# A change to a kernel

A Trainium2 kernel in raw Bass. Each change is traced through the code before it is run; then its result is given, and at the end why.

## The inputs

From the reference program:

~~~python
D_MODEL = 2048
BATCH = 1
SEQ = 512
DEPTH = 1
DEC_BATCH = 8
DEC_SEQ = 4
PAST_LEN = 1024
PAGE_SIZE = 128
HEAD_DIM = 128
N_HEADS = D_MODEL // HEAD_DIM
N_KV_HEADS = N_HEADS // 4
GROUP = N_HEADS // N_KV_HEADS
Q_DIM = N_HEADS * HEAD_DIM
KV_DIM = N_KV_HEADS * HEAD_DIM
QKV_DIM = Q_DIM + 2 * KV_DIM
D_FF = 4 * D_MODEL
N_MIXERS = 2
N_FOX_LAYERS = (DEPTH + 1) // 2
FOX_Q_BLOCK = 128
MOBA_BLOCK = 256
MOBA_TOPK = 3
MOBA_Q_BLOCK = 32
FGATE_BIAS = 3.0
RMS_EPS = 1e-6
F32 = jnp.float32
kernel_name = "fox_moba_hybrid_decode_step"
_drawn_inputs = setup_inputs
def setup_inputs(seed: int = 0) -> dict:
    key = jax.random.key(seed)
    ks = jax.random.split(key, 20)
    n_pages = PAST_LEN // PAGE_SIZE
    n_used = DEC_BATCH * n_pages
    n_pool = n_used + n_used // 4
    nrm = jax.random.normal
    x_prompt = nrm(ks[0], (BATCH, SEQ, D_MODEL), F32)
    x_sample = nrm(ks[1], (DEC_BATCH, DEC_SEQ, D_MODEL), F32)
    cache_k = nrm(ks[2], (DEPTH, n_pool, PAGE_SIZE, N_KV_HEADS, HEAD_DIM), F32)
    cache_v = nrm(ks[3], (DEPTH, n_pool, PAGE_SIZE, N_KV_HEADS, HEAD_DIM), F32)
    cache_logf = jax.nn.log_sigmoid(FGATE_BIAS + nrm(ks[4], (N_FOX_LAYERS, n_pool, PAGE_SIZE, N_HEADS), F32))
    page_table = jax.random.permutation(ks[5], n_pool)[:n_used].reshape(DEC_BATCH, n_pages).astype(jnp.int32)
    attn_norm = 1.0 + 0.02 * nrm(ks[6], (DEPTH, D_MODEL), F32)
    w_qkv = nrm(ks[7], (DEPTH, D_MODEL, QKV_DIM), F32) * D_MODEL ** -0.5
    q_norm = 1.0 + 0.02 * nrm(ks[8], (DEPTH, HEAD_DIM), F32)
    k_norm = 1.0 + 0.02 * nrm(ks[9], (DEPTH, HEAD_DIM), F32)
    w_fgate = nrm(ks[10], (N_FOX_LAYERS, D_MODEL, N_HEADS), F32) * D_MODEL ** -0.5
    b_fgate = FGATE_BIAS + 0.1 * nrm(ks[11], (N_FOX_LAYERS, N_HEADS), F32)
    w_o = nrm(ks[12], (DEPTH, Q_DIM, D_MODEL), F32) * Q_DIM ** -0.5
    mlp_norm = 1.0 + 0.02 * nrm(ks[13], (DEPTH, D_MODEL), F32)
    w_up = nrm(ks[14], (DEPTH, D_MODEL, D_FF), F32) * D_MODEL ** -0.5
    w_down = nrm(ks[15], (DEPTH, D_FF, D_MODEL), F32) * D_FF ** -0.5
    return {"x_prompt": x_prompt, "x_sample": x_sample, "cache_k": cache_k, "cache_v": cache_v,
            "cache_logf": cache_logf, "page_table": page_table, "attn_norm": attn_norm, "w_qkv": w_qkv,
            "q_norm": q_norm, "k_norm": k_norm, "w_fgate": w_fgate, "b_fgate": b_fgate, "w_o": w_o,
            "mlp_norm": mlp_norm, "w_up": w_up, "w_down": w_down}
def setup_inputs(seed=0):
    import zlib
    import numpy as np
    out = dict(_drawn_inputs(seed))
    spreads = {}
    factors = {'attn_norm': 2.779, 'q_norm': 8.0, 'mlp_norm': 3.134}
    for name, (base, spread) in spreads.items():
        noise = np.random.default_rng([zlib.crc32(name.encode()), seed]).standard_normal(out[name].shape)
        drawn = base * np.exp(spread * noise) if base else spread * noise
        out[name] = __import__('jax').numpy.asarray(drawn.astype(out[name].dtype))
    for name, factor in factors.items():
        out[name] = (out[name] * factor).astype(out[name].dtype)
    return out
~~~

## The kernel

This version passes the check below. Parts that the changes do not touch are left out, as marked.

~~~python
from contextlib import ExitStack
import concourse.bass as bass
from concourse import mybir
F32 = mybir.dt.float32
F32R = mybir.dt.float32r
I32 = mybir.dt.int32
ACT = mybir.ActivationFunctionType
ALU = mybir.AluOpType
AX = mybir.AxisListType
P = 128
BIG = 1.0e30
def fox_layer(nc, x_prompt, x_sample, cache_k, cache_v, cache_logf, page_table, attn_norm, w_qkv, q_norm,
              k_norm, w_fgate, b_fgate, w_o, mlp_norm, w_up, w_down,
              y_prompt, y_sample, nk_prompt, nv_prompt, nf_prompt, nk_sample, nv_sample, nf_sample):
    _, SEQ, D = x_prompt.shape
    NB, DS, _ = x_sample.shape
    _, NPOOL, PAGE, NKV, HD = cache_k.shape
    NH = cache_logf.shape[3]
# ... lines 19 to 21 left out
    NS = NB * DS
    T = SEQ + NS
    HALF = T // 2
    QT = SEQ // P
    TT = QT + 1
    KC = D // P
    UC = 8
    FB = UC
    NBLK = DFF // P // FB
    KVC = NKV * HD
# ... lines 32 to 34 left out
    R = 32
    RQ = GRP * DS
    assert PAGE == P and HD == P and SEQ == 4 * P and HALF * 4 <= 2048 and NPG == 8 and KC == 2 * UC
    assert NH == 16 and GRP == 4 and NB == 8 and NKV * R == P and NPG * NH == P
    with ExitStack() as ctx:
# ... lines 40 to 43 left out
        def at(name, shape, dt, offset=None):
            n = 4
            for s in shape[1:]:
                n *= s
            if offset is None:
                offset = top[0]
                top[0] += -(-n // 64) * 64
            return nc.alloc_sbuf_tensor_at(name, shape, dt, offset=offset), offset, offset + n
        xT, _, _ = at("xT", [P, KC, T], F32)
        act_hi, act_at, _ = at("act_hi", [P, KC, T], F32R)
        act_lo, _, act_end = at("act_lo", [P, KC, T], F32R)
        kq, kq_at, _ = at("kq", [P, NKV + NH, T], F32)
        vT, vT_at, _ = at("vT", [P, NKV, T], F32)
        w_raw, _, _ = at("w_raw", [P, 4, UC, P], F32)
        w_hi, _, _ = at("w_hi", [P, 2, UC, P], F32R)
        w_lo, _, _ = at("w_lo", [P, 2, UC, P], F32R)
        tmp_a, tmp_a_at, _ = at("tmp_a", [P, 2, T], F32)
        tmp_b, tmp_b_at, _ = at("tmp_b", [P, 2, T], F32)
        tmp_c, tmp_c_at, _ = at("tmp_c", [P, 2, T], F32)
        ident, _, _ = at("ident", [P, P], F32)
        ones, _, _ = at("ones", [P, P], F32)
        tri, _, _ = at("tri", [P, P], F32)
        earlier, _, _ = at("earlier", [P, P], F32)
        causal, _, _ = at("causal", [P, P], F32)
        expand, _, _ = at("expand", [NH, P], F32)
        own, _, _ = at("own", [P, NB, NB], F32)
        tok_sel, _, _ = at("tok_sel", [P, DS], F32)
        tok_mask, _, _ = at("tok_mask", [P, DS], F32)
        eps_t, _, _ = at("eps_t", [P, 1], F32)
        g_attn, _, _ = at("g_attn", [P, KC], F32)
        g_mlp, _, _ = at("g_mlp", [P, KC], F32)
        g_kq, _, _ = at("g_kq", [P, NKV + NH], F32)
        g_qk1, _, _ = at("g_qk1", [P, 2], F32)
        bf, _, _ = at("bf", [NH, 1], F32)
        pages, _, _ = at("pages", [1, NB * NPG], I32)
        tokc, _, _ = at("tokc", [P, TT + QT, NH], F32)
        nmax, _, _ = at("nmax", [P, 2, QT], F32)
        rsum, _, _ = at("rsum", [P, 2, QT], F32)
        rinv, _, _ = at("rinv", [P, 2, QT], F32)
        pg_off, _, _ = at("pg_off", [P, NB], F32)
        new_sum, _, _ = at("new_sum", [P, NB, DS], F32)
        new_key, _, _ = at("new_key", [P, NB, DS], F32)
        new_q, _, _ = at("new_q", [P, NB], F32)
        s_ckn, _, _ = at("s_ckn", [P, 2, DS], F32)
        s_cq, _, _ = at("s_cq", [P, 2, 1], F32)
        s_nmax, _, _ = at("s_nmax", [P, 2, 1], F32)
        s_nbias, _, _ = at("s_nbias", [P, 2, 1], F32)
        s_rsum, _, _ = at("s_rsum", [P, 2, 1], F32)
        s_rinv, _, _ = at("s_rinv", [P, 2, 1], F32)
        p_new, _, _ = at("p_new", [P, NS], F32)
        p_newT, _, _ = at("p_newT", [NS, P], F32)
        s_outr, _, _ = at("s_outr", [P, P], F32)
        k_pack, _, _ = at("k_pack", [P, 2, NKV, DS], F32)
        q_pack, _, end = at("q_pack", [P, 2, NKV, R], F32)
        assert end <= nc.sbuf_usable_end, (end, nc.sbuf_usable_end)
        x_tok, _, e = at("x_tok", [P, TT, D], F32, act_at)
        assert e <= act_end
        u_hi, _, e = at("u_hi", [P, FB, T], F32R, kq_at)
        u_lo, _, e = at("u_lo", [P, FB, T], F32R, e)
        fz, _, _ = at("fz", [NH, 2, T], F32, tmp_a_at)
        fe, _, _ = at("fe", [NH, 2, T], F32, tmp_b_at)
        lfT, _, o = at("lfT", [NH, T], F32, tmp_c_at)
# ... lines 106 to 113 stand in the diff
        q_st, _, o = at("q_st", [P, 2, SEQ], F32, o)
        v_st, _, o = at("v_st", [P, QT, P], F32, o)
        assert o <= act_end
        v_page, _, o = at("v_page", [P, 2, NPG, KVC], F32, scr)
        kcT, _, o = at("kcT", [P, 2, NKV, 4 * P], F32, o)
        sprob, _, o = at("sprob", [P, 2, PAST + NS], F32, o)
        assert o <= act_end
        k_page, _, o = at("k_page", [P, 4, KVC], F32, vT_at)
        assert o <= vT_at + 4 * NKV * T
        c_dec, _, o = at("c_dec", [P, 2, PAST], F32, tmp_a_at)
        assert o <= tmp_c_at
        spT, _, _ = at("spT", [P, NPG, P], F32, tmp_c_at)
        lf_page, _, _ = at("lf_page", [P, NB * NPG, NH], F32, kq_at + 4 * T * (NKV + NH - 4))
        c_pg, _, _ = at("c_pg", [P, NB, PAGE], F32, kq_at + 4 * T * (NKV + NH - 2))
        ps = ctx.enter_context(nc.psum_tensor("ps", [P, 8, 512], F32))
# ... lines 129 to 134 stand in the diff
            return ps[0:rows, 2 * slot:2 * slot + 2, 0:HALF]
        const_made = sem("const_made")
        const_loaded = sem("const_loaded")
        gains_made = sem("gains_made")
        sel_made = sem("sel_made")
        pages_loaded = sem("pages_loaded")
# ... lines 141 to 157 left out
        acc_free = [sem("acc_free0"), sem("acc_free1")]
# ... lines 159 to 162 left out
        c_stored = sem("c_stored")
# ... lines 164 to 166 left out
        head_done = sem("head_done")
        v_evac = sem("v_evac")
        lf_loaded = sem("lf_loaded")
        kv_turned = sem("kv_turned")
        vtok_made = sem("vtok_made")
        ktok_made = sem("ktok_made")
        kv_stored = sem("kv_stored")
# ... lines 174 to 181 left out
        c_loaded = [sem("c_loaded0"), sem("c_loaded1")]
# ... lines 183 to 185 left out
        max_made = sem("max_made")
# ... lines 187 to 228 left out
        U_V, U_K, U_Q, U_O, U_M = 2, 10, 18, 50, 82
        T_V, T_K, T_Q, T_O, T_M = 1, 5, 9, 25, 41
        BLK_U, BLK_T = 32, 24
        assert U_M + BLK_U * NBLK == 338
        w_f_v = w_fgate[0].rearrange("(k p) n -> p k n", p=P)
        w_qkv_v = w_qkv[0].rearrange("(k p) n -> p k n", p=P)
# ... lines 235 to 239 left out
        def _(sp):
            def load_unit(i, k, src):
                if not isinstance(i, int) or 4 * i + k >= 4:
                    sp.wait_ge(w_lo_made, 4 * i + (k - 3))
                sp.dma_start(w_raw[:, k % 4, :, 0:src.shape[2]], src).then_inc(w_loaded[k % 4], 16)
            def cols(view, half, col):
                return view[:, half * UC:(half + 1) * UC, col:col + P] if isinstance(col, int) else \
                    view[:, half * UC:(half + 1) * UC, bass.ds(col, P)]
            gw = D // 4
            for n in range(4):
                sp.dma_start(x_tok[:, 0:QT, n * gw:(n + 1) * gw],
                             x_prompt[0].rearrange("(t p) d -> p t d", p=P)[:, :, n * gw:(n + 1) * gw]
                             ).then_inc(x_loaded[n], 16)
# ... lines 253 to 268 stand in the diff
                for half in range(2):
                    u = U_V + 2 * n + half
                    load_unit(u // 4, u % 4, cols(w_qkv_v, half, D + KVC + n * P))
            for n in range(NKV):
                for half in range(2):
                    u = U_K + 2 * n + half
                    load_unit(u // 4, u % 4, cols(w_qkv_v, half, D + n * P))
                if n == 0:
                    sp.wait_ge(f_chain, 5)
                    sp.dma_start(c_rows, cT[:, 0:SEQ]).then_inc(c_stored, 16)
            with sp.Fori(0, NH // 2) as i:
                for k in range(4):
                    load_unit(i + (U_Q + k) // 4, (U_Q + k) % 4, cols(w_qkv_v, k % 2, i * (2 * P) + (k // 2) * P))
# ... lines 282 to 287 stand in the diff
            sp.wait_ge(vtok_made, 2 * NKV)
            sp.dma_start(nv_prompt[0, 0].rearrange("(t p) g d -> p t (g d)", p=P), v_tok[:, 0:QT, :]).then_inc(kv_stored, 16)
            sp.dma_start(nv_sample[0].rearrange("b i g d -> (b i) (g d)"), v_tok[0:NS, QT, :]).then_inc(kv_stored, 16)
# ... lines 291 to 304 stand in the diff
                    load_c_row(i, k)
            sp.wait_ge(pages_loaded, 16)
            kp = cache_k[0].rearrange("n p g d -> n p (g d)")
            vp = cache_v[0].rearrange("n p g d -> n p (g d)")
            def page_numbers(i, k, ps_):
                return [sp.value_load(pages[0:1, bass.ds((2 * i + k) * NPG + p, 1)] if not isinstance(i, int) else
                                      pages[0:1, (2 * i + k) * NPG + p:(2 * i + k) * NPG + p + 1],
                                      min_val=0, max_val=NPOOL - 1) for p in ps_]
            def load_v(k, p, reg):
                sp.dma_start(v_page[:, k, p, :], vp[bass.ds(reg, 1)].rearrange("o p f -> p (o f)")
                             ).then_inc(vpage_loaded[k], 16)
            def load_pages(i, k, late):
                regs = page_numbers(i, k, range(NPG))
                for p in range(NPG):
                    if not (isinstance(i, int) and 2 * i + k == 0 and p < 4):
                        sp.wait_ge(k_turned, (2 * i + k) * NPG + (p - 3))
                    sp.dma_start(k_page[:, p % 4, :], kp[bass.ds(regs[p], 1)].rearrange("o p f -> p (o f)")
# ... lines 322 to 326 left out
                    if p == 4 and isinstance(i, int) and 2 * i + k == 0:
                        sp.wait_ge(out_evac, NH)
# ... lines 329 to 364 left out
            for c in range(KC):
# ... lines 366 to 369 left out
                sp.dma_start(y_sample.rearrange("b i d -> (b i) d")[:, c * P:(c + 1) * P],
                             x_tok[0:NS, QT, c * P:(c + 1) * P]).then_inc(y_stored, 16)
            sp.wait_ge(y_stored, 32 * KC)
            sp.wait_ge(kv_stored, 64)
            sp.wait_ge(lf_stored, 32)
        @block.gpsimd
        def _(pool):
            nc.gpsimd.memset(ident[:], 0.0).then_inc(const_made, 1)
# ... lines 378 to 388 left out
            nc.gpsimd.affine_select(out=own[:], in_=ones[:, 0:NB * NB].rearrange("p (a b) -> p a b", a=NB),
                                    compare_op=ALU.is_equal, fill=0.0, base=0,
                                    pattern=[[1, NB], [-1, NB]], channel_multiplier=0).then_inc(const_made, 1)
            nc.gpsimd.affine_select(out=expand[:].rearrange("p (g h i) -> p g h i", g=NKV, i=DS),
                                    in_=ones[0:NH, :].rearrange("p (g h i) -> p g h i", g=NKV, i=DS),
# ... lines 394 to 402 left out
            for d in range(1, NPG):
                pool.wait_ge(const_made, n_const)
                nc.gpsimd.affine_select(out=earlier[:], in_=earlier[:], compare_op=ALU.not_equal, fill=1.0,
                                        base=d * NH, pattern=[[-1, P]], channel_multiplier=1
                                        ).then_inc(const_made, 1)
                n_const += 1
            pool.dma_start(pages[:], page_table.rearrange("(o b) n -> o (b n)", o=1)).then_inc(pages_loaded, 16)
# ... lines 410 to 416 stand in the diff
                            for p in range(NPG)]
                    for p in range(NPG):
                        pool.dma_start(lf_page[:, bass.ds(i * NPG + p, 1), :],
                                       cache_logf[0, bass.ds(regs[p], 1)].rearrange("o p h -> p o h")
                                       ).then_inc(lf_loaded, 16)
            def add_squares(c0):
                for c in range(3, KC, 2):
                    pool.wait_ge(sq_made, c0 + c + 1)
                    if c > 3:
                        pool.wait_ge(sq_added_pool, (c0 // KC) * 7 + (c - 3) // 2)
                    nc.gpsimd.tensor_tensor(tmp_c[:, 1, :], tmp_c[:, 1, :], tmp_b[:, 1, :], ALU.add
                                            ).then_inc(sq_added_pool, 1)
            def lo_of_chunks(n0):
                for c in range(1, KC, 2):
# ... lines 431 to 440 stand in the diff
                               ).then_inc(c_cached, 16)
# ... lines 442 to 448 stand in the diff
                                      if not isinstance(i, int) else kq[:, 4 * i + k + NKV, 0:SEQ]).then_inc(q_staged, 1)
                if later:
                    pool.wait_ge(max_made, 16 * i + 4 * (k - 1))
                pool.wait_ge(c_loaded[k % 2], 32 * i + 16 * (k // 2) + 16)
                nc.gpsimd.tensor_tensor(c_diag[:, k % 2], c_row[:, k % 2].rearrange("p (t s) -> p t s", s=P),
                                        causal[:].unsqueeze(1).to_broadcast([P, QT, P]), ALU.add
                                        ).then_inc(cdiag_made, 1)
                if k == 3:
                    if not isinstance(i, int) or i >= 1:
                        pool.wait_ge(pv_done, 4 * i)
                    nc.gpsimd.tensor_copy(v_st[:], v_tok[:, 0:QT, bass.ds(i * P, P)] if not isinstance(i, int)
                                          else v_tok[:, 0:QT, i * P:(i + 1) * P]).then_inc(v_staged, 1)
            for k in range(4):
                stage(0, k)
            with pool.Fori(1, NKV) as i:
# ... lines 464 to 467 left out
            def pack(i, k):
                c0 = SEQ + 2 * DS * i + DS * k
                if not isinstance(i, int):
                    pool.wait_ge(new_scored, 2 * i + (k - 1))
                src = kq[:, NKV:NKV + NH, c0:c0 + DS] if isinstance(i, int) else kq[:, NKV:NKV + NH, bass.ds(c0, DS)]
                nc.gpsimd.tensor_copy(q_pack[:, k, :, 0:RQ].rearrange("p g (h i) -> p g h i", i=DS),
                                      src.rearrange("p (g h) i -> p g h i", g=NKV))
                nc.gpsimd.tensor_copy(k_pack[:, k], kq[:, 0:NKV, c0:c0 + DS] if isinstance(i, int) else
                                      kq[:, 0:NKV, bass.ds(c0, DS)]).then_inc(q_packed, 1)
# ... lines 477 to 492 left out
        def _(act):
            def split(i, k):
# ... lines 495 to 497 left out
                nc.scalar.copy(w_hi[:, k % 2], w_raw[:, k % 4]).then_inc(w_hi_made, 1)
# ... lines 499 to 510 left out
            def hi_of_chunks(n0):
                for c in range(KC):
                    act.wait_ge(scaled, n0 + c + 1)
                    nc.scalar.copy(act_hi[:, c, :], tmp_a[:, c % 2, :]).then_inc(act_hi_made, 1)
# ... lines 515 to 522 left out
            nc.scalar.copy(halves(fz[:, 0, :]), acc(0, NH)).then_inc(acc_free[0], 1)
# ... lines 524 to 527 left out
            def v_tile(i, k):
# ... lines 529 to 533 left out
                nc.scalar.copy(halves(vT[:, 2 * i + k, :]), acc(t % 2)).then_inc(acc_free[t % 2], 1)
# ... lines 535 to 543 left out
            def kq_tile(i, k, u0, t0, m0):
                u, t, m = u0 + 2 * k, t0 + k, m0 + k
                first = isinstance(i, int) and m + 2 * i == 0
                split(i + (u + 2) // 4, (u + 2) % 4)
                if not first:
                    head_root(2 * i + m - 1)
                split(i + (u + 3) // 4, (u + 3) % 4)
                act.wait_ge(unit_used, 4 * i + u + 2)
                if not (isinstance(i, int) and m + 2 * i < 2):
                    act.wait_ge(head_done, 2 * i + m - 1)
                elif first:
                    act.wait_ge(f_chain, 5)
                nc.scalar.copy(halves(tmp_a[:, m % 2, :]), acc(t % 2))
                nc.scalar.activation(halves(tmp_b[:, m % 2, :]), acc(t % 2), ACT.Square).then_inc(acc_free[t % 2], 1)
            for i in range(NKV // 2):
                for k in range(2):
                    kq_tile(i, k, U_K, T_K, 0)
# ... lines 561 to 572 stand in the diff
                    act.wait_ge(score_done, 16 * i + 4 * k + t + 1)
                    if t == 0 and not isinstance(i, int):
                        act.wait_ge(p_turned, 4 * i + (k - 3))
                    bias = tokc[:, TT + t, bass.ds(4 * i + k, 1)] if not isinstance(i, int) else \
                        tokc[:, TT + t, 4 * i + k:4 * i + k + 1]
                    nc.scalar.activation(probs[:, k, t, 0:w], ps[:, t, 0:w], ACT.Identity, bias=bias, scale=SCALE
                                         ).then_inc(logit_made, 1)
            def exps(i, k):
                if not isinstance(i, int) or 4 * i + k >= 2:
                    act.wait_ge(rinv_made, 4 * i + (k - 1))
                for t in range(QT):
                    w = (t + 1) * P
                    act.wait_ge(max_made, 16 * i + 4 * k + t + 1)
# ... lines 586 to 588 left out
            def take_pT(i, k):
                act.wait_ge(p_turned, 4 * i + k + 1)
                if not isinstance(i, int) or 4 * i + k >= 2:
                    act.wait_ge(pv_done, 4 * i + (k - 1))
                nc.scalar.copy(pT[:, k % 2, 0:4 * P], ps[:, 4, :]).then_inc(pT_act, 1)
            def take_out(i, k):
                act.wait_ge(pv_done, 4 * i + k + 1)
# ... lines 596 to 605 stand in the diff
                    take_out(0, k - 3)
            with act.Fori(1, NKV) as i:
                for k in range(4):
                    logits(i, k)
# ... lines 610 to 617 left out
            def take_kT(i, k, p):
# ... lines 619 to 621 left out
                nc.scalar.copy(kcT[:, p // 4, :, (p % 4) * P:(p % 4 + 1) * P],
# ... lines 623 to 629 left out
            def take_spT(i, k):
# ... lines 631 to 633 left out
                nc.scalar.copy(spT[:].rearrange("p n r -> p (n r)"), psf[:, 5 * 512:7 * 512]).then_inc(spT_made, 1)
# ... lines 635 to 652 left out
            act.wait_ge(s_out, NB)
            for c in range(KC):
                nc.scalar.copy(act_hi[:, c, :], kq[:, NKV + c, :]).then_inc(mix_hi, 1)
            def o_tile(i, k, start):
# ... lines 657 to 659 left out
                act.wait_ge(acc_free[t % 2], i + t // 2 + 1)
                if not start:
                    (act.wait_ge(sq_added_dve, 6 + i) if k == 0 else act.wait_ge(sq_added_pool, 6 + i))
                src = xT[:, 2 * i + k, :] if isinstance(i, int) else \
# ... lines 664 to 673 left out
            def up_tile(j, i, k):
# ... lines 675 to 678 left out
                nc.scalar.activation(halves(tmp_a[:, k, :]), acc(t % 2), ACT.Relu).then_inc(acc_free[t % 2], 1)
# ... lines 680 to 704 left out
        def _(dve):
# ... lines 706 to 712 left out
            for c in range(KC + 1):
                if c < KC:
                    dve.wait_ge(x_turned, c + 1)
                    nc.vector.tensor_copy(xT[:, c, :], psf[:, 1024 * (c % 2):1024 * (c % 2) + T]).then_inc(xT_made, 1)
# ... lines 717 to 720 left out
            def scale_chunks(n, gain):
# ... lines 722 to 724 left out
                for c in range(KC):
# ... lines 726 to 730 left out
                    if c % 2 == 1:
                        dve.wait_ge(act_hi_made, KC * n + c)
# ... lines 733 to 750 left out
            dve.wait_ge(acc_free[0], 1)
# ... lines 752 to 779 left out
            nc.vector.tensor_copy(new_sum[:].rearrange("p b i -> p (b i)"), ps[:, 7, 0:NS]).then_inc(new_spread, 1)
# ... lines 781 to 785 left out
            nc.vector.tensor_tensor(new_sum[:], new_sum[:], tok_sel[:].unsqueeze(1).to_broadcast([P, NB, DS]),
# ... lines 787 to 793 left out
            def norm_head(m, s):
# ... lines 795 to 799 left out
                dst = kq[:, m, :] if isinstance(m, int) else kq[:, bass.ds(m, 1), :].rearrange("p o t -> p (o t)")
                gain = g_kq[:, m:m + 1] if isinstance(m, int) else g_kq[:, bass.ds(m, 1)]
                nc.vector.scalar_tensor_tensor(out=dst, in0=tmp_a[:, s, :], scalar=gain, in1=tmp_c[:, 1, :],
                                               op0=ALU.mult, op1=ALU.mult).then_inc(head_done, 1)
# ... lines 804 to 810 stand in the diff
                split(i + (u + 3) // 4, (u + 3) % 4)
            dve.wait_ge(gains_made, 3)
            dve.wait_ge(c_stored, 16)
# ... lines 814 to 819 stand in the diff
            nc.vector.tensor_copy(pg_off[:], ps[:, 6, 0:NB]).then_inc(csum_evac, 1)
# ... lines 821 to 839 stand in the diff
                    dve.wait_ge(logit_made, 16 * i + 4 * k + t + 1)
                    if t:
                        nc.vector.tensor_tensor(probs[:, k, t, 0:t * P], probs[:, k, t, 0:t * P],
                                                c_row[:, k % 2, 0:t * P], ALU.subtract)
                    ins = nc.vector.tensor_tensor(probs[:, k, t, t * P:(t + 1) * P], probs[:, k, t, t * P:(t + 1) * P],
                                                  c_diag[:, k % 2, t], ALU.subtract)
                    ins.then_inc(bias_sub, 1)
                    dve.wait_ge(bias_sub, 16 * i + 4 * k + t + 1)
                    nc.vector.tensor_reduce(nmax[:, k % 2, t:t + 1], probs[:, k, t, 0:(t + 1) * P], AX.X, ALU.max,
                                            negate=True).then_inc(max_made, 1)
            def normalise(i, k):
# ... lines 851 to 853 left out
                for t in range(QT):
                    w = (t + 1) * P
                    ins = nc.vector.tensor_scalar(probs[:, k, t, 0:w], probs[:, k, t, 0:w],
                                                  rinv[:, k % 2, t:t + 1], None, ALU.mult)
                ins.then_inc(normed, 1)
            def take_pT(i, k):
                dve.wait_ge(p_turned, 4 * i + k + 1)
# ... lines 861 to 871 stand in the diff
                for k in range(4):
                    bias_and_max(i, k)
                    normalise(*((i, k - 1) if k >= 1 else (i - 1, 3)))
# ... lines 875 to 884 left out
            def s_logits(i, k):
                b = 2 * i + k
                sl = (lambda t, n: t[:, b, :] if n else t[:, b:b + 1]) if isinstance(i, int) else \
                    (lambda t, n: t[:, bass.ds(b, 1), :].rearrange("p o i -> p (o i)") if n else t[:, bass.ds(b, 1)])
# ... lines 889 to 906 left out
            def s_spread(i, k):
                dve.wait_ge(s_exp, 2 * i + k + 1)
                b = 2 * i + k
                row = own[:, b, :] if isinstance(i, int) else own[:, bass.ds(b, 1), :].rearrange("p o b -> p (o b)")
                nc.vector.tensor_tensor(p_new[:].rearrange("p (b i) -> p b i", i=DS),
                                        sprob[:, k, PAST:PAST + DS].unsqueeze(1).to_broadcast([P, NB, DS]),
                                        row.unsqueeze(2).to_broadcast([P, NB, DS]), ALU.mult).then_inc(s_pnew, 1)
                nc.vector.reciprocal(s_rinv[:, k], s_rsum[:, k])
            def take_new(i, k):
                dve.wait_ge(s_turned, 2 * i + k + 1)
                nc.vector.tensor_copy(p_newT[:], ps[0:NS, 7, P:2 * P]).then_inc(p_newT_made, 1)
# ... lines 918 to 920 left out
            def s_output(i, k):
# ... lines 922 to 924 left out
                src = ps[:, 7, 2 * P:3 * P].rearrange("p (g r) -> p g r", g=NKV)[:, :, 0:RQ]
                nc.vector.tensor_copy(dst.rearrange("p (g h) i -> p g h i", g=NKV),
                                      src.rearrange("p g (h i) -> p g h i", i=DS)).then_inc(s_out, 1)
# ... lines 928 to 963 left out
            def o_tile(i, k, start):
# ... lines 965 to 970 left out
                nc.vector.tensor_tensor(halves(dst), halves(dst), acc(t % 2), ALU.add).then_inc(acc_free[t % 2], 1)
                if k == 0 and not start:
                    dve.wait_ge(sq_made, KC + 2 * i + k + 1)
# ... lines 974 to 981 left out
            def up_tile(j, i, k):
# ... lines 983 to 986 left out
                dve.wait_ge(acc_free[t % 2], j * (BLK_T // 2) + i + (t // 2 + 1))
# ... lines 988 to 996 left out
            def down_tile(j, i, k, ahead=True):
# ... lines 998 to 1003 left out
                nc.vector.tensor_tensor(halves(dst), halves(dst), acc(t % 2), ALU.add).then_inc(acc_free[t % 2], 1)
# ... lines 1005 to 1015 left out
            for c in range(KC):
                dve.wait_ge(y_turned, c + 1)
                nc.vector.tensor_copy(x_tok[0:NS, QT, c * P:(c + 1) * P],
                                      psf[0:NS, 1024 * (c % 4) + SEQ:1024 * (c % 4) + SEQ + P]).then_inc(y_evac_dve, 1)
        @block.tensor
        def _(pe):
            token_tiles = [(t * P, P) for t in range(QT)] + [(SEQ, NS)]
            pe.wait_ge(const_made, 5)
            for c in range(KC):
# ... lines 1025 to 1028 left out
                for t, (t0, n) in enumerate(token_tiles):
                    o = 1024 * (c % 2) + t0
                    ins = pe.transpose(psf[:, o:o + n], x_tok[0:n, t, c * P:(c + 1) * P], ident[0:n, 0:n])
                ins.then_inc(x_turned, 1)
            def column_sums(srcs, out, signal):
                for a in range(2):
                    for n, src in enumerate(srcs):
                        ins = pe.matmul(out[:, a, :], ones[:], src[:, a * HALF:(a + 1) * HALF],
                                        start=n == 0, stop=n == len(srcs) - 1)
                ins.then_inc(signal, 1)
            def unit(i, k, out, hi, lo, first, last, chunk_waits=None):
                pe.wait_ge(w_lo_made, 4 * i + k + 1)
                s = k % 2
                for c in range(UC):
# ... lines 1043 to 1048 left out
                    for a in range(2):
                        h = hi(c)[:, a * HALF:(a + 1) * HALF]
                        ins = pe.matmul(out[:, a, :], w_lo[:, s, c, :], h, start=False, stop=last and c == UC - 1)
                ins.then_inc(unit_used, 1)
                return ins
            def model_tile(i, u, t, waits=None, between=None, wait_acc=True):
                if wait_acc:
                    pe.wait_ge(acc_free[t % 2], i + t // 2)
                out = acc(t % 2)
                for half in range(2):
                    uu = u + half
                    unit(i + uu // 4, uu % 4, out, lambda c: act_hi[:, half * UC + c, :],
                         lambda c: act_lo[:, half * UC + c, :], half == 0, half == 1,
                         None if waits is None else (lambda c: waits(half * UC + c)))
# ... lines 1063 to 1073 left out
            def turn_gates():
# ... lines 1075 to 1077 left out
                for n in range(TT + QT):
                    t0, w = token_tiles[n] if n < TT else token_tiles[n - TT]
                    src = (lfT if n < TT else cT)[:, t0:t0 + w]
                    pe.transpose(ps[0:w, 6, n * NH:(n + 1) * NH], src, ident[0:NH, 0:NH])
                pe.matmul(ps[:, 7, 0:NS], expand[:], cT[:, SEQ:T], start=True, stop=True).then_inc(f_turned, 1)
# ... lines 1083 to 1086 left out
            def head_sums(i, m):
                t, s = T_K + m, m % 2
                pe.wait_ge(acc_free[t % 2], i + t // 2 + 1)
                if not (isinstance(i, int) and 2 * i + m == 0):
                    pe.wait_ge(head_std, 2 * i + m)
                column_sums([tmp_b[:, s, :]], acc(2), head_ssq)
            def kq_tile(i, k, u0, t0, m0):
                u, t, m = u0 + 2 * k, t0 + k, m0 + k
                first = isinstance(i, int) and m + 2 * i == 0
                model_tile(i, u, t, between=None if first else (lambda: head_sums(i, m - 1)))
# ... lines 1097 to 1102 stand in the diff
                ins = pe.matmul(psf[:, 3072 + b * PAGE:3072 + (b + 1) * PAGE],
                                lf_page[:, b * NPG:(b + 1) * NPG, :].rearrange("p n h -> p (n h)"), tri[:],
                                start=True, stop=True)
# ... lines 1106 to 1124 stand in the diff
            def scores(i, k):
                pe.wait_ge(q_staged, 4 * i + k + 1)
                if not (isinstance(i, int) and 4 * i + k == 0):
                    pe.wait_ge(logit_made, 16 * i + 4 * k)
                for t in range(QT):
                    w = (t + 1) * P
                    keys = kq[:, i, 0:w] if isinstance(i, int) else kq[:, bass.ds(i, 1), 0:w].rearrange("p o s -> p (o s)")
                    pe.matmul(ps[:, t, 0:w], q_st[:, k % 2, t * P:(t + 1) * P], keys, start=True, stop=True
                              ).then_inc(score_done, 1)
            PT_AT = [0, 4 * P, 8 * P, 7 * P]
            def turn_probs(i, k):
# ... lines 1136 to 1139 left out
                for j in range(QT):
                    for t in range(j, QT):
                        o = 4 * 512 + PT_AT[j] + (t - j) * P
                        ins = pe.transpose(psf[:, o:o + P], probs[:, k, t, j * P:(j + 1) * P], ident[:])
                ins.then_inc(p_turned, 1)
            def values(i, k):
# ... lines 1146 to 1150 left out
                for j in range(QT):
                    w = (QT - j) * P
                    ins = pe.matmul(ps[:, 7, j * P:SEQ], v_st[:, j, :], pT[:, k % 2, PT_AT[j]:PT_AT[j] + w],
                                    start=j == 0, stop=j == QT - 1, skip_group_check=True)
                ins.then_inc(pv_done, 1)
# ... lines 1156 to 1171 left out
            pe.wait_ge(out_evac, NH)
            def turn_page(i, k, p):
# ... lines 1174 to 1177 left out
                for g in range(NKV):
                    ins = pe.transpose(ps[:, p % 2, g * P:(g + 1) * P], k_page[:, p % 4, g * P:(g + 1) * P], ident[:])
                ins.then_inc(k_turned, 1)
            def score_half(i, k, half):
# ... lines 1182 to 1188 left out
                for g in range(NKV):
                    ins = pe.matmul(psf[g * R:(g + 1) * R, o:o + 512], q_pack[:, k, g, :], kcT[:, half, g, :],
                                    start=True, stop=True)
                ins.then_inc(half_scored, 1)
            def score_new(i, k):
                for g in range(NKV):
                    ins = pe.matmul(psf[g * R:(g + 1) * R, 2048:2048 + DS], q_pack[:, k, g, :], k_pack[:, k, g, :],
                                    start=True, stop=True)
                ins.then_inc(new_scored, 1)
            def turn_sprob(i, k):
# ... lines 1199 to 1204 left out
                pe.transpose(ps[0:NS, 7, P:2 * P], p_new[:], ident[:]).then_inc(s_turned, 1)
            def s_values(i, k):
# ... lines 1207 to 1213 left out
                for g in range(NKV):
                    ins = pe.matmul(ps[g * R:(g + 1) * R, 7, 0:P], p_newT[:, g * R:(g + 1) * R],
                                    v_tok[0:NS, QT, g * P:(g + 1) * P], start=False, stop=True)
                ins.then_inc(s_pv, 1)
            def turn_out(i, k):
                pe.wait_ge(s_scaled, 2 * i + k + 1)
                pe.transpose(ps[:, 7, 2 * P:3 * P], s_outr[:], ident[:]).then_inc(s_outT, 1)
# ... lines 1221 to 1258 left out
            def up_tiles(j, i, waits=None):
                for k in range(2):
                    u, t = U_M + 2 * k, T_M + k
                    pe.wait_ge(acc_free[t % 2], j * (BLK_T // 2) + i + t // 2)
                    for half in range(2):
                        uu = u + half
                        unit(j * (BLK_U // 4) + i + uu // 4, uu % 4, acc(t % 2),
                             lambda c: act_hi[:, half * UC + c, :], lambda c: act_lo[:, half * UC + c, :],
                             half == 0, half == 1,
                             None if waits is None or k else (lambda c: waits(half * UC + c)))
            def down_tiles(j, i, waits=None):
                for k in range(4):
                    u, t = U_M + 2 * FB + k, T_M + FB + k
                    pe.wait_ge(acc_free[t % 2], j * (BLK_T // 2) + 2 * i + t // 2)
                    unit(j * (BLK_U // 4) + i + u // 4, u % 4, acc(t % 2), lambda c: u_hi[:, c, :],
                         lambda c: u_lo[:, c, :], True, True, waits if k == 0 else None)
            def mlp_block(j, first_waits=None):
                if first_waits is not None:
                    up_tiles(j, 0, first_waits)
                with pe.Fori(1 if first_waits is not None else 0, FB // 2) as i:
# ... lines 1279 to 1285 left out
            pe.wait_ge(acc_free[0], (T_M + NBLK * BLK_T) // 2 + 1)
            pe.wait_ge(acc_free[1], (T_M + NBLK * BLK_T) // 2)
            for c in range(KC):
# ... lines 1289 to 1294 left out
                pe.transpose(psf[0:NS, o + SEQ:o + SEQ + P], xT[:, c, SEQ:T], ident[:]).then_inc(y_turned, 1)
# ... lines 1296 to 1309 left out
    depth, _, _, nkv, hd = inputs["cache_k"].shape
    nfox, _, _, nh = inputs["cache_logf"].shape
# ... lines 1312 to 1318 left out
~~~

## The check

Each version is built for the chip and then run in the instruction-level simulator with its race detector on. The run must end, and the outputs must be finite and agree with the reference within bounds. A version can fail by a data race, a semaphore race, a deadlock, NaN or inf, wrong values, a read of memory that it has not written, or a refusal by the build. The simulator fills memory that was never written with NaN and refuses most reads of bytes that still belong to an earlier tile. The race detector takes semaphore waits and drains, with what follows from them, as order. Queue order serves between TensorE's matmuls and transposes, except in the row-tile case below; on another engine it does not order a compute instruction's write after an earlier compute instruction's read, whatever the distance. It also counts as data races, when nothing orders them, two engines on one PSUM bank and 32-partition quadrant, reads included; two matmuls from different row tiles of one tiling mode into one bank and quadrant; and two Pool instructions in which different Q7 cores both read or both write the same 16 partitions, the cores being counted from each operand's start partition. A wait on an engine's compute instruction covers its earlier compute instructions. Most reads of SBUF or PSUM bytes last written under another tensor's name are refused, padding included.

## Change 1, to the kernel above

~~~diff
--- before.py
+++ after.py
@@ -106,8 +106,8 @@
         cT, _, _ = at("cT", [NH, T], F32, o)
         v_tok, _, o = at("v_tok", [P, TT, KVC], F32, act_at)
         scr = o
-        k_tok, _, _ = at("k_tok", [P, TT, KVC], F32, scr)
         probs, _, o = at("probs", [P, 4, QT, SEQ], F32, scr)
+        k_tok, _, _ = at("k_tok", [P, TT, KVC], F32, o)
         pT, _, o = at("pT", [P, 2, 10 * P], F32, o)
         c_row, _, o = at("c_row", [P, 2, SEQ], F32, o)
         c_diag, _, o = at("c_diag", [P, 2, QT, P], F32, o)
@@ -129,6 +129,7 @@
         psf = ps[:, :, :].rearrange("p b n -> p (b n)")
         c_rows = nc.dram_tensor("c_rows", [NH, SEQ], F32).ap()
         c_cache = nc.dram_tensor("c_cache", [NB, NH, NPG, PAGE], F32).ap()
+        TURN_AT = [3072, 1024, 0]
         def halves(ap):
             return ap.rearrange("p (a n) -> p a n", a=2)
         def acc(slot, rows=P):
@@ -253,16 +254,16 @@
                 sp.dma_start(x_tok[0:NS, QT, n * gw:(n + 1) * gw],
                              x_sample.rearrange("b i d -> (b i) d")[:, n * gw:(n + 1) * gw]
                              ).then_inc(x_loaded[n], 16)
-            load_unit(0, 0, w_f_v[:, 0:UC, :])
-            load_unit(0, 1, w_f_v[:, UC:KC, :])
-            load_unit(0, 2, cols(w_qkv_v, 0, D + KVC))
-            load_unit(0, 3, cols(w_qkv_v, 1, D + KVC))
             with nc.allow_non_contiguous_dma(reason="small vectors, one element a partition"):
                 sp.dma_start(g_attn[:], attn_norm[0].rearrange("(c p) -> p c", p=P)).then_inc(const_loaded, 16)
                 sp.dma_start(g_mlp[:], mlp_norm[0].rearrange("(c p) -> p c", p=P)).then_inc(const_loaded, 16)
                 sp.dma_start(g_qk1[:, 0:1], k_norm.rearrange("o p -> p o")).then_inc(const_loaded, 16)
                 sp.dma_start(g_qk1[:, 1:2], q_norm.rearrange("o p -> p o")).then_inc(const_loaded, 16)
                 sp.dma_start(bf[:], b_fgate.rearrange("o h -> h o")).then_inc(const_loaded, 16)
+            load_unit(0, 0, w_f_v[:, 0:UC, :])
+            load_unit(0, 1, w_f_v[:, UC:KC, :])
+            load_unit(0, 2, cols(w_qkv_v, 0, D + KVC))
+            load_unit(0, 3, cols(w_qkv_v, 1, D + KVC))
             load_unit(1, 0, cols(w_qkv_v, 0, D + KVC + P))
             load_unit(1, 1, cols(w_qkv_v, 1, D + KVC + P))
             for n in range(2, NKV):
@@ -282,6 +283,16 @@
             for u in range(U_O, U_O + 4):
                 k = u - U_O
                 load_unit(u // 4, u % 4, cols(w_o_v, k % 2, (k // 2) * P))
+            sp.wait_ge(c_stored, 16)
+            sp.wait_ge(kv_turned, 1)
+            def load_c_row(i, k):
+                if not isinstance(i, int) or 4 * i + k >= 2:
+                    sp.wait_ge(max_made, 16 * i + 4 * (k - 1))
+                row = c_rows[bass.ds(4 * i + k, 1), :] if not isinstance(i, int) else c_rows[4 * i + k:4 * i + k + 1, :]
+                sp.dma_start(c_row[:, k % 2, :], row.rearrange("o s -> (o s)").partition_broadcast(P)
+                             ).then_inc(c_loaded[k % 2], 16)
+            for k in range(2):
+                load_c_row(0, k)
             sp.wait_ge(tokc_made, 1)
             sp.dma_start(nf_prompt[0, 0].rearrange("(t p) h -> p t h", p=P), tokc[:, 0:QT, :]).then_inc(lf_stored, 16)
             sp.dma_start(nf_sample[0].rearrange("b i h -> (b i) h"), tokc[0:NS, QT, :]).then_inc(lf_stored, 16)
@@ -291,14 +302,7 @@
             sp.wait_ge(ktok_made, 2 * NKV)
             sp.dma_start(nk_prompt[0, 0].rearrange("(t p) g d -> p t (g d)", p=P), k_tok[:, 0:QT, :]).then_inc(kv_stored, 16)
             sp.dma_start(nk_sample[0].rearrange("b i g d -> (b i) (g d)"), k_tok[0:NS, QT, :]).then_inc(kv_stored, 16)
-            sp.wait_ge(c_stored, 16)
-            def load_c_row(i, k):
-                if not isinstance(i, int) or 4 * i + k >= 2:
-                    sp.wait_ge(max_made, 16 * i + 4 * (k - 1))
-                row = c_rows[bass.ds(4 * i + k, 1), :] if not isinstance(i, int) else c_rows[4 * i + k:4 * i + k + 1, :]
-                sp.dma_start(c_row[:, k % 2, :], row.rearrange("o s -> (o s)").partition_broadcast(P)
-                             ).then_inc(c_loaded[k % 2], 16)
-            for k in range(4):
+            for k in range(2, 4):
                 load_c_row(0, k)
             with sp.Fori(1, NKV) as i:
                 for k in range(4):
@@ -410,7 +414,6 @@
             pool.wait_ge(const_loaded, 16 * 5)
             nc.gpsimd.tensor_copy(g_kq[:, 0:NKV], g_qk1[:, 0:1].to_broadcast([P, NKV])).then_inc(gains_made, 1)
             nc.gpsimd.tensor_copy(g_kq[:, NKV:NKV + NH], g_qk1[:, 1:2].to_broadcast([P, NH])).then_inc(gains_made, 1)
-            pool.wait_ge(pages_loaded, 16)
             def load_cached_gates(a, b):
                 with pool.Fori(a, b) as i:
                     regs = [pool.value_load(pages[0:1, bass.ds(i * NPG + p, 1)], min_val=0, max_val=NPOOL - 1)
@@ -431,10 +434,10 @@
                     pool.wait_ge(act_hi_made, n0 + c + 1)
                     nc.gpsimd.tensor_tensor(act_lo[:, c, :], tmp_a[:, 1, :], act_hi[:, c, :], ALU.subtract
                                             ).then_inc(act_lo_pool, 1)
-            load_cached_gates(0, 1)
             add_squares(0)
             lo_of_chunks(0)
-            load_cached_gates(1, NB)
+            pool.wait_ge(pages_loaded, 16)
+            load_cached_gates(0, NB)
             pool.wait_ge(csum_evac, 3)
             for p in range(NPG):
                 pool.dma_start(c_cache[:, :, p, :].rearrange("b h p -> h b p"), c_pg[p * NH:(p + 1) * NH]
@@ -442,7 +445,7 @@
             def stage(i, k):
                 later = not isinstance(i, int) or 4 * i + k >= 2
                 if not later and k == 0:
-                    pool.wait_ge(kv_stored, 64)
+                    pool.wait_ge(kv_turned, 1)
                 if later:
                     pool.wait_ge(score_done, 16 * i + 4 * (k - 1))
                 nc.gpsimd.tensor_copy(q_st[:, k % 2, :], kq[:, bass.ds(4 * i + (k + NKV), 1), 0:SEQ].rearrange("p o s -> p (o s)")
@@ -561,12 +564,14 @@
             with act.Fori(0, NH // 2) as i:
                 for k in range(2):
                     kq_tile(i, k, U_Q, T_Q, NKV)
+            for g in range(NKV):
+                act.wait_ge(kv_turned, g + 1)
+                o = TURN_AT[g % 3]
+                nc.scalar.copy(v_tok[:, 0:QT, g * P:(g + 1) * P],
+                               psf[:, o:o + SEQ].rearrange("p (t d) -> p t d", d=P)).then_inc(vtok_made, 1)
+                nc.scalar.copy(v_tok[0:NS, QT, g * P:(g + 1) * P], psf[0:NS, o + SEQ:o + SEQ + P]
+                               ).then_inc(vtok_made, 1)
             head_root(NKV + NH - 1)
-            for g in range(NKV):
-                act.wait_ge(kv_turned, 2 * g + 1)
-                nc.scalar.copy(v_tok[:, 0:QT, g * P:(g + 1) * P],
-                               psf[:, 0:SEQ].rearrange("p (t d) -> p t d", d=P)).then_inc(vtok_made, 1)
-                nc.scalar.copy(v_tok[0:NS, QT, g * P:(g + 1) * P], psf[0:NS, SEQ:SEQ + P]).then_inc(vtok_made, 1)
             def logits(i, k):
                 for t in range(QT):
                     w = (t + 1) * P
@@ -596,10 +601,11 @@
                 dst = kq[:, bass.ds(4 * i + (k + NKV), 1), 0:SEQ].rearrange("p o s -> p (o s)") \
                     if not isinstance(i, int) else kq[:, 4 * i + k + NKV, 0:SEQ]
                 nc.scalar.copy(dst, ps[:, 7, :]).then_inc(out_evac, 1)
-            act.wait_ge(kv_stored, 64)
             for k in range(4):
                 logits(0, k)
                 exps(0, k)
+                if k == 2:
+                    act.wait_ge(kv_stored, 64)
                 if k >= 2:
                     take_pT(0, k - 2)
                 if k >= 3:
@@ -804,7 +810,7 @@
             def kq_tile(i, k, u0, m0):
                 u, m = u0 + 2 * k, m0 + k
                 split(i + (u + 2) // 4, (u + 2) % 4)
-                if k == 1 and m0:
+                if k == 1 and m0 and not isinstance(i, int):
                     dve.wait_ge(c_cached, 16 * NPG)
                 if not (isinstance(i, int) and m + 2 * i == 0):
                     norm_head(2 * i + (m - 1), (m - 1) % 2)
@@ -814,6 +820,8 @@
             for i in range(NKV // 2):
                 for k in range(2):
                     kq_tile(i, k, U_K, 0)
+            for k in range(2):
+                kq_tile(0, k, U_Q, NKV)
             dve.wait_ge(csum_done, 1)
             nc.vector.tensor_copy(c_pg[:].rearrange("p b n -> p (b n)"), psf[:, 3072:4096]).then_inc(csum_evac, 1)
             dve.wait_ge(csum_done, 2)
@@ -821,19 +829,20 @@
             dve.wait_ge(csum_evac, 2)
             nc.vector.tensor_tensor(c_pg[:], c_pg[:], pg_off[:].unsqueeze(2).to_broadcast([P, NB, PAGE]), ALU.add
                                     ).then_inc(csum_evac, 1)
-            with dve.Fori(0, NH // 2) as i:
+            with dve.Fori(1, NH // 2) as i:
                 for k in range(2):
                     kq_tile(i, k, U_Q, NKV)
+            for g in range(NKV):
+                dve.wait_ge(kv_turned, NKV + g + 1)
+                o = TURN_AT[(NKV + g) % 3]
+                nc.vector.tensor_copy(k_tok[:, 0:QT, g * P:(g + 1) * P],
+                                      psf[:, o:o + SEQ].rearrange("p (t d) -> p t d", d=P)
+                                      ).then_inc(ktok_made, 1)
+                nc.vector.tensor_copy(k_tok[0:NS, QT, g * P:(g + 1) * P], psf[0:NS, o + SEQ:o + SEQ + P]
+                                      ).then_inc(ktok_made, 1)
             norm_head(NKV + NH - 1, 1)
             dve.wait_ge(head_done, NKV + NH)
             nc.vector.memset(c_dec[:], 0.0).then_inc(cdec_zeroed, 1)
-            for g in range(NKV):
-                dve.wait_ge(kv_turned, 2 * g + 2)
-                nc.vector.tensor_copy(k_tok[:, 0:QT, g * P:(g + 1) * P],
-                                      psf[:, 1024:1024 + SEQ].rearrange("p (t d) -> p t d", d=P)
-                                      ).then_inc(ktok_made, 1)
-                nc.vector.tensor_copy(k_tok[0:NS, QT, g * P:(g + 1) * P], psf[0:NS, 1024 + SEQ:1024 + SEQ + P]
-                                      ).then_inc(ktok_made, 1)
             def bias_and_max(i, k):
                 dve.wait_ge(cdiag_made, 4 * i + k + 1)
                 for t in range(QT):
@@ -861,11 +870,12 @@
                 if not isinstance(i, int) or 4 * i + k >= 2:
                     dve.wait_ge(pv_done, 4 * i + (k - 1))
                 nc.vector.tensor_copy(pT[:, k % 2, 4 * P:10 * P], psf[:, 5 * 512:5 * 512 + 6 * P]).then_inc(pT_dve, 1)
-            dve.wait_ge(kv_stored, 64)
             for k in range(4):
                 bias_and_max(0, k)
                 if k >= 1:
                     normalise(0, k - 1)
+                if k == 2:
+                    dve.wait_ge(kv_stored, 64)
                 if k >= 2:
                     take_pT(0, k - 2)
             with dve.Fori(1, NKV) as i:
@@ -1097,6 +1107,8 @@
             for i in range(NKV // 2):
                 for k in range(2):
                     kq_tile(i, k, U_K, T_K, 0)
+            for k in range(2):
+                kq_tile(0, k, U_Q, T_Q, NKV)
             pe.wait_ge(lf_loaded, 16 * NB * NPG)
             pe.wait_ge(new_spread, 1)
             for b in range(NB):
@@ -1106,19 +1118,23 @@
             ins.then_inc(csum_done, 1)
             pe.wait_ge(csum_evac, 1)
             pe.matmul(ps[:, 6, 0:NB], earlier[:], c_pg[:, :, PAGE - 1], start=True, stop=True).then_inc(csum_done, 1)
-            with pe.Fori(0, NH // 2) as i:
+            with pe.Fori(1, NH // 2) as i:
                 for k in range(2):
                     kq_tile(i, k, U_Q, T_Q, NKV)
-            head_sums(0, NKV + NH - 1)
-            pe.wait_ge(acc_free[0], T_O // 2)
-            pe.wait_ge(acc_free[1], T_O // 2)
-            for g in range(NKV):
-                for which, (src, made, off) in enumerate(((vT, vtok_made, 0), (kq, ktok_made, 1024))):
-                    if g:
-                        pe.wait_ge(made, 2 * g)
-                    for t, (t0, w) in enumerate(token_tiles):
-                        ins = pe.transpose(psf[0:w, off + t * P:off + (t + 1) * P], src[:, g, t0:t0 + w], ident[:])
-                    ins.then_inc(kv_turned, 1)
+            for n in range(2 * NKV):
+                if n in (1, 2):
+                    pe.wait_ge(acc_free[2 - n], (T_O - 1 + n) // 2)
+                elif n - 3 in range(NKV):
+                    pe.wait_ge(vtok_made, 2 * (n - 3) + 2)
+                elif n:
+                    pe.wait_ge(ktok_made, 2 * (n - 3 - NKV) + 2)
+                if n == NKV:
+                    head_sums(0, NKV + NH - 1)
+                src = vT if n < NKV else kq
+                for t, (t0, w) in enumerate(token_tiles):
+                    o = TURN_AT[n % 3] + t * P
+                    ins = pe.transpose(psf[0:w, o:o + P], src[:, n % NKV, t0:t0 + w], ident[:])
+                ins.then_inc(kv_turned, 1)
             pe.wait_ge(vtok_made, 2 * NKV)
             pe.wait_ge(ktok_made, 2 * NKV)
             pe.wait_ge(head_std, NKV + NH)
~~~

### Trace

**Step 1. The hunks in order.**
- Layout: `k_tok` moves from `scr` to the offset after `probs`, which `pT` also takes.
- `TURN_AT = [3072, 1024, 0]` is added: PSUM banks 6-7, 2-3, 0-1.
- SP: the small gain loads go ahead of units 0-3. `load_c_row(0, 0..1)` moves ahead of the gate stores, behind `c_stored` 16 and a new wait, `kv_turned` 1. Rows 2-3 stay after the `nk` stores.
- Pool: the `pages_loaded` wait and all gate loads go after `lo_of_chunks(0)`. `stage(0, 0)` waits `kv_turned` 1 in place of `kv_stored` 64.
- ACT: `vtok` evacuation precedes `head_root(19)` and uses `TURN_AT`. The `kv_stored` wait moves to k == 2, before `take_pT(0, 0)`.
- DVE: the first Q pair is peeled before the csum work, and `c_cached` is waited only for loop i. `ktok` evacuation precedes `norm_head(19)`. The `kv_stored` wait moves to k == 2.
- PE: the first Q pair is peeled before csum. Eight transposes rotate over three bank pairs, with `head_sums(0, 19)` at n == 4.

**Step 2. Space and aliases.** T = 544, so `act_hi` plus `act_lo` is 2·16·544·4 = 69632 bytes. From `act_at`: `v_tok` 0-10240, `probs` to 43008, `k_tok` and `pT` both 43008-53248 (5·512·4 = 2·10·128·4 = 10240), `c_row` to 57344, `c_diag` to 61440, `q_st` to 65536, `v_st` to 67584. The last is below 69632. `k_tok` overlaps `pT` and nothing else that is live with it.

**Step 3. Can `pT` be written while the `nk` stores still read `k_tok`?** `pT` is written only by the two `take_pT` functions. Each engine's first call is at k == 2, directly after `wait_ge(kv_stored, 64)`. Four stores of 16 each make 64, so that wait means all four have landed. `probs` no longer touches `k_tok`, so `logits(0, 0)` and `logits(0, 1)` may run earlier. The 4P and 6P copies then write all ten blocks of a `pT` half under its own name before `values`.

**Step 4. Do the early writes hit activations still being read?** `v_tok`, `c_row`, `c_diag` and `q_st` lie over `act_hi` and `act_lo`. Their first writers wait `kv_turned` at 1 or more, or follow a `c_loaded` that did. That increment is on a PE transpose issued after all projection matmuls, and a wait on it covers the earlier PE instructions. `k_tok` waits 5 or more. The regions are therefore released.

**Step 5. `stage(0, 0)` reads `kq[:, 4]`: is DVE's write of it ordered without `kv_stored`?** The last Q tile is global tile 24. PE takes its slot after `acc_free[0]` covers tile 22, whose ACT copy waited `head_done` 2·6 + 5 - 1 = 16, so heads 0-15 are done. The first `kv_turned` follows tile 24, which covers heads 4 and 5, and also K heads 0-3 that PE turns.
`stage(0, 3)` copies `v_tok` into `v_st`. It waits `score_done` 8, and PE issues scores only after `vtok_made` 8. The lost wait is replaced there too.

**Step 6. SP order and row buffers.** Row 0 increments `c_loaded0` to 16 and row 2 takes it to 32. Row 2 waits `max_made` 4, which follows `cdiag_made` 1, which follows the Pool wait for 16, so the two loads are not in flight together. The same chain with `max_made` 8 serves row 3. DRAM `c_rows` is read after `c_stored` 16.
Could `kv_turned` 1 stall SP for ever? Units to 49 are loaded before. Units 50-53 need `w_lo_made` 47-50, and the last DVE Q tile splits 50 and 51. PE gets all it needs for n = 0. Moving the small vectors first removes no wait: the first four unit loads have none.

**Step 7. The peeled pair and csum.** On every engine the tile order remains K pairs, then Q pair 0. PE `kq_tile(0, 1)` runs `head_sums(0, 4)` inside, and DVE's peeled tile needs only `norm_head(4)`. DVE has split units through 23 before it waits `csum_done` 1. PE used 18-21, so PE reaches csum. ACT takes no part in csum. PE's `csum_evac` 1 comes from DVE's next copy. No cycle is seen.

Does skipping `c_cached` at i = 0 corrupt bytes? `lf_page` lies in `kq` slots 16-17 and `c_pg` in 18-19 (4096 of 4352 bytes each). The peeled tiles write heads 3 and 4. Loop i = 1, k = 0 writes head 5, then k = 1 waits `c_cached` 128, long before head 16.

**Step 8. Gate loads.** `load_cached_gates(0, NB)` comes directly after `pages_loaded` 16, and makes 64 loads of 16 = 1024, which is PE's `16 * NB * NPG`. The Pool work now ahead of it, `add_squares(0)` and `lo_of_chunks(0)`, does not need gates.

**Step 9. PSUM for the turns.** n = 0 takes banks 6-7 with no new wait. Earlier readers there are DVE's `c_pg` copy (`csum_evac` 1, waited) and the `pg_off` copy. Is the latter ordered? DVE splits unit 24 only after the csum block, and PE tile i = 1, k = 1 waits for that `w_lo_made`; it covers the earlier DVE copy. `new_spread` covers bank 7's older use. The bank 6 `tokc` evacuation is in omitted lines; its order with PE is not moved earlier.

n = 1 uses banks 2-3 after `acc_free[1]` 25//2 = 12, the odd tiles 1-23. n = 2 uses banks 0-1 after `acc_free[0]` 26//2 = 13, the even tiles 0-24. Both counts are the full totals.

**Step 10. Rotation.** n = 3 waits `vtok_made` 2 (pair 6-7), n = 4 waits 4 (2-3), n = 5 waits 6 (0-1), n = 6 waits 8 (6-7), n = 7 waits `ktok_made` 2, which freed the 2-3 of n = 4. Readers use `TURN_AT[g % 3]` and `TURN_AT[(NKV + g) % 3]`, matching n. The five transposes cover o to o + 640; the fifth writes 32 partitions and the copies read `0:NS` there, so nothing unwritten is read.

**Step 11. Deadlock round `head_sums(0, 19)`.** At n == 4 PE needs `acc_free[0]` 13 and `head_std` 19. ACT supplies both in its last Q tile, which runs `head_root(18)`. ACT then needs only `kv_turned` 1-4 before `head_root(19)`. DVE takes `kv_turned` 5-8, then `norm_head(19)`. PE's n = 7 needs DVE's first K copy alone. The sums go to `acc(2)`, banks 4-5, away from the rotation. The final `vtok_made` 8, `ktok_made` 8 and `head_std` 20 waits guard the banks for scores and turned probabilities.

**Step 12. Operands.** The evacuations are ACT and DVE fp32 reads of PSUM, which the Trainium skill's PSUM page allows; Pool has no PSUM operand. Peeled integer i uses the path the K tiles take.

**Step 13. Weighing.** No fault was found. The riskiest access is `pT` over `k_tok` while the stores read it, closed by `wait_ge(kv_stored, 64)` before both first `take_pT` calls. Next is n = 0 in banks 6-7, closed by `w_lo_made`. The forecast is a pass, with a small doubt for omitted lines.

Verdict before the run: it passes the check (chance of passing: 90 in 100).

### Result

The version passed the check.

## Why change 1 passed

A near version failed with a data race:

~~~text
PsumBankConflict: PSUM bank conflict (core 0): Activation READ(ps) and the earlier PE WRITE(ps) both use PSUM bank 0, partitions 0-31, and nothing orders them: the earlier instruction is PE instruction #2555 and engine Activation is only synchronized with PE instructions through #2541.
Prior Instruction I-5884 :  PE Matmult out=[dt.float32@ps_set+384:[[4096, 128], [1, 128]]] in=[dt.float32@ident_60_set:[[128, 128], [1, 128]], dt.float32@vT_53_set+1472:[[2176, 128], [1, 128]]] start_tensor_calc=True stop_tensor_calc=True is_transpose=True tile_size=(128, 128) tile_position=(0, 0) 
[cut]
~~~

From that version to this one:

~~~diff
--- before.py
+++ after.py
@@ -1124,5 +1124,5 @@
             for n in range(2 * NKV):
                 if n in (1, 2):
-                    pe.wait_ge(acc_free[2 - n], T_O // 2)
+                    pe.wait_ge(acc_free[2 - n], (T_O - 1 + n) // 2)
                 elif n - 3 in range(NKV):
                     pe.wait_ge(vtok_made, 2 * (n - 3) + 2)
~~~

The tightest place is the turn n = 2, which writes at `TURN_AT[2]` = 0, banks 0-1. `acc(0)` uses those banks, and ACT reads the last Q tile there. The slot-0 tiles are 0, 2, ..., 24, thirteen in all. `(T_O - 1 + n) // 2` with `T_O` = 25 gives 13 at n = 2, so tile 24's ACT reads have finished. At n = 1 it gives 12, the total of the odd tiles 1-23.

The near version waited `T_O // 2` = 12 for both. That covers only up to tile 22 in slot 0. Its message shows a PE transpose with output at `ps` offset 384 and input at `vT` offset 1472 = 2·544 + 384: g = 2, token tile 3, so n = 2. The unordered ACT read of bank 0 is likely tile 24's copy or Square, since the ACT instruction is cut.

The rule is that two engines on one bank and 32-partition quadrant must be ordered, reads included. The message and the Trainium skill's PSUM page agree on it. The skill reports `PSUM_COLLISION` and wrong data on trn2; this near version on a chip is not run.

The trace in hindsight. Step 9 decided it: n = 2 "after `acc_free[0]` 26//2 = 13, the even tiles 0-24". The recount gives 24 + 2 = 26, half is 13, and the even tiles number 13; the near run shows that 12 fails. Step 13 ranked other accesses as riskier and left this one out.

Step 11 rests on left-out lines for `head_std` ("ACT supplies both"), and step 9 for the bank 6 `tokc` evacuation. The pass settles both for the simulator only, along with the `pT` over `k_tok` reuse of step 3.

To carry over. When transposes take over PSUM banks from alternating accumulator slots, count each slot's tiles separately: with an odd total (25 here) one slot has one more release, so one halved count serves only the other slot.
